# A change to a kernel

A Trainium2 kernel in Tile. Each change is traced through the code before it is run; then its result is given, and at the end why.

## The inputs

From the reference program:

~~~python
D_MODEL = 2048
BATCH = 1
SEQ = 512
DEPTH = 2
MIX_WIDTH = D_MODEL
EPS = 1e-6
BLOCK = 128
NEG = -1e30
SWA_WIDTH = MIX_WIDTH // 2
SWA_HEAD_DIM = 64
SWA_Q_HEADS = SWA_WIDTH // SWA_HEAD_DIM
SWA_KV_HEADS = 2
SWA_GROUP = SWA_Q_HEADS // SWA_KV_HEADS
WINDOW = 128
MLA_WIDTH = MIX_WIDTH - SWA_WIDTH
MLA_V_DIM = 128
MLA_HEADS = MLA_WIDTH // MLA_V_DIM
MLA_NOPE_DIM = 128
MLA_ROPE_DIM = 64
MLA_QK_DIM = MLA_NOPE_DIM + MLA_ROPE_DIM
Q_LORA_RANK = 384
KV_LORA_RANK = 256
ROPE_THETA = 10000.0
A_Q = SWA_Q_HEADS * SWA_HEAD_DIM
A_KV = SWA_KV_HEADS * SWA_HEAD_DIM
A_GATE = SWA_WIDTH
B_GATE = MLA_WIDTH
IN_WIDTH = A_Q + 2 * A_KV + A_GATE + Q_LORA_RANK + KV_LORA_RANK + MLA_ROPE_DIM + B_GATE
kernel_name = "hybrid_swa_sink_alibi_mla_gated_trunk"
_drawn_inputs = setup_inputs
def setup_inputs(seed: int = 0) -> dict:
    key = jax.random.key(seed)
    ks = jax.random.split(key, 11)
    f32 = jnp.float32
    x = jax.random.normal(ks[0], (BATCH, SEQ, D_MODEL), f32)
    attn_norm_g = 1.0 + 0.02 * jax.random.normal(ks[1], (DEPTH, D_MODEL), f32)
    w_in = jax.random.normal(ks[2], (DEPTH, D_MODEL, IN_WIDTH), f32) * D_MODEL ** -0.5
    swa_sinks = 0.5 * jax.random.normal(ks[3], (DEPTH, SWA_Q_HEADS), f32)
    q_a_norm_g = 1.0 + 0.02 * jax.random.normal(ks[4], (DEPTH, Q_LORA_RANK), f32)
    kv_a_norm_g = 1.0 + 0.02 * jax.random.normal(ks[5], (DEPTH, KV_LORA_RANK), f32)
    w_q_b = jax.random.normal(ks[6], (DEPTH, Q_LORA_RANK, MLA_HEADS * MLA_QK_DIM), f32) * Q_LORA_RANK ** -0.5
    w_kv_b = jax.random.normal(ks[7], (DEPTH, KV_LORA_RANK, MLA_HEADS * (MLA_NOPE_DIM + MLA_V_DIM)), f32) * KV_LORA_RANK ** -0.5
    w_out = jax.random.normal(ks[8], (DEPTH, MIX_WIDTH, D_MODEL), f32) * MIX_WIDTH ** -0.5
    final_norm_g = 1.0 + 0.02 * jax.random.normal(ks[9], (D_MODEL,), f32)
    return {"x": x, "attn_norm_g": attn_norm_g, "w_in": w_in, "swa_sinks": swa_sinks,
            "q_a_norm_g": q_a_norm_g, "kv_a_norm_g": kv_a_norm_g, "w_q_b": w_q_b,
            "w_kv_b": w_kv_b, "w_out": w_out, "final_norm_g": final_norm_g}
def setup_inputs(seed=0):
    import zlib
    import numpy as np
    out = dict(_drawn_inputs(seed))
    spreads = {}
    factors = {'attn_norm_g': 7.417,
     'swa_sinks': 11.348,
     'q_a_norm_g': 8.0,
     'kv_a_norm_g': 8.0,
     'final_norm_g': 7.753}
    for name, (base, spread) in spreads.items():
        noise = np.random.default_rng([zlib.crc32(name.encode()), seed]).standard_normal(out[name].shape)
        drawn = base * np.exp(spread * noise) if base else spread * noise
        out[name] = __import__('jax').numpy.asarray(drawn.astype(out[name].dtype))
    for name, factor in factors.items():
        out[name] = (out[name] * factor).astype(out[name].dtype)
    return out
~~~

## The kernel

This version passes the check below. Parts that the changes do not touch are left out, as marked.

~~~python
from contextlib import ExitStack
import numpy as np
import concourse.bass as bass
import concourse.tile as tile
from concourse import mybir
from concourse.masks import make_identity
from concourse._compat import with_exitstack
F32 = mybir.dt.float32
F32R = mybir.dt.float32r
I32 = mybir.dt.int32
AF = mybir.ActivationFunctionType
ALU = mybir.AluOpType
P = 128
D = 2048
S = 512
L = 2
NB = S // P
KT = D // P
EPS = 1e-6
NEG = -1e30
SWA_H = 16
SWA_D = 64
MLA_H = 8
QLR = 384
KVLR = 256
ROPE = 64
MLA_SCALE = 192 ** -0.5
SLOPES = [2.0 ** (-8.0 * (h + 1) / SWA_H) for h in range(SWA_H)]
NBLK = 83
WBUF = 4
RBUF = 3
AHEAD = 3
SAHEAD = (3, 6, 12)
LAG = 14
FETCH = (4, 6)
STORELAG = 26
TDMA = (3, 3, 4)
NWARM = 3
RLEAD = 9
RSTEPS = (8, 3)
BLOCKS = {1: (0, 0), 2: (1, 0), 3: (1, 1)}
SUMS = {5: 0, 6: 1, 7: 2, 4: 3}
STAGE = {1: "A", 7: "E", 5: "B", 6: "B", 2: "D", 4: "D", 3: "C"}
FILLS = ([3, 6, 8, 8, 8, 8, 2, 2, 1, 4], [2, 4, 6, 9, 8, 7, 1, 4, 1, 4])
@with_exitstack
def trunk_kernel(ctx: ExitStack, tc, xT, x, g_in, w_lr, w_in, sinks, g_q, g_kv, w_qn, w_qr, w_kv, w_out, g_fin,
                 cos, sin, dist, tri, cmask, qscale, islope, out):
    nc = tc.nc
    const = ctx.enter_context(tc.tile_pool(name="const", bufs=1))
    blkp = ctx.enter_context(tc.tile_pool(name="blkp", bufs=NBLK))
    wp = ctx.enter_context(tc.tile_pool(name="wp", bufs=WBUF))
    small = ctx.enter_context(tc.tile_pool(name="small", bufs=6))
    rp = ctx.enter_context(tc.tile_pool(name="rp", bufs=1))
    dram = ctx.enter_context(tc.tile_pool(name="dram", bufs=1, space=bass.MemoryType.DRAM))
    psum = ctx.enter_context(tc.tile_pool(name="psum", bufs=8, space=bass.MemoryType.PSUM))
    def blk(dt=F32):
        return blkp.tile([P, S], dt, tag="blk", name="blk")
    def bank():
        return psum.tile([P, S], F32, tag="ps", name="ps")
    def sm4(n=NB):
        return small.tile([P, 8], F32, tag="sm", name="sm", bufs=32)[:, :n]
    def load_const(src, shape, name, eng=None):
        t = const.tile(shape, F32, name=name)
        (eng or nc.gpsimd).dma_start(t, src)
        return t
    g_in_sb = load_const(g_in, [P, L, KT], "g_in_sb", nc.sync)
    ident = const.tile([P, P], F32, name="ident")
    make_identity(nc, ident)
    ones = const.tile([P, P], F32, name="ones")
    nc.vector.memset(ones, 1.0)
    ones_r = const.tile([P, P], F32R, name="ones_r")
    nc.vector.tensor_copy(ones_r, ones)
    warm = const.tile([P, 1], F32, name="warm")
    nc.scalar.activation(warm, ones[:, 0:1], AF.Tanh)
    wsrc = blk()
    nc.vector.memset(wsrc, 0.0)
    wps = bank()
    for _ in range(NWARM):
        nc.tensor.matmul(wps, lhsT=ones, rhs=wsrc, start=True, stop=True)
    g_q_sb = load_const(g_q, [P, L, 3], "g_q_sb")
    g_kv_sb = load_const(g_kv, [P, L, 2], "g_kv_sb")
    dist_sb = load_const(dist, [P, 2 * P], "dist_sb")
    cmask_sb = load_const(cmask, [P, S], "cmask_sb")
    tri_sb = load_const(tri, [P, P], "tri_sb")
    cos_sb = load_const(cos, [P, S], "cos_sb")
    sin_sb = load_const(sin, [P, S], "sin_sb")
    qsc_sb = load_const(qscale, [P, 8], "qsc_sb")
    isl_sb = load_const(islope, [P, SWA_H], "isl_sb")
    sink_sb = load_const(sinks.rearrange("(o l) h -> o (l h)", o=1).broadcast_to([P, L * SWA_H]), [P, L * SWA_H], "sink_sb")
    sdiv_sb = const.tile([P, L, SWA_H], F32, name="sdiv_sb")
    nc.vector.tensor_tensor(out=sdiv_sb, in0=sink_sb.rearrange("p (l h) -> p l h", l=L),
                            in1=isl_sb[:, None, :].broadcast_to([P, L, SWA_H]), op=ALU.mult)
    x_scr = dram.tile([S, D], F32, name="x_scr")
    t_scr = [dram.tile([4, 2, 4, P, 1024], F32, name=f"t_scr{l}") for l in range(L)]
    def split(src, hi, lo):
        nc.scalar.copy(hi, src)
        nc.vector.tensor_tensor(out=lo, in0=src, in1=hi.bitcast(F32), op=ALU.subtract)
    def split_scaled(src, g, hi, lo):
        nc.scalar.activation(hi, src, AF.Copy, scale=g)
        nc.vector.scalar_tensor_tensor(out=lo, in0=src, scalar=g, in1=hi.bitcast(F32), op0=ALU.mult, op1=ALU.subtract)
    def mm3(ps, lh, ll, rh, rl, first, last):
        nc.tensor.matmul(ps, lhsT=lh, rhs=rh, start=first, stop=False)
        nc.tensor.matmul(ps, lhsT=lh, rhs=rl, start=False, stop=False)
        nc.tensor.matmul(ps, lhsT=ll, rhs=rh, start=False, stop=last)
    def load_weight(src, n):
        raw = blk()
        nc.sync.dma_start(raw[:, :n], src)
        return raw, n
    def split_weight(rn):
        raw, n = rn
        hi, lo = blk(F32R), blk(F32R)
        split(raw[:, :n], hi[:, :n], lo[:, :n])
        return hi, lo
    def rsqrt(v, n):
        hx = sm4(n)
        nc.vector.tensor_scalar(out=hx, in0=v, scalar1=-0.5, scalar2=None, op0=ALU.mult)
        sh = small.tile([P, 8], I32, tag="shi", name="shi", bufs=2)[:, :n]
# ... lines 118 to 127 left out
        return y
    def token_sums(ps, col, accs, t0=0, n=NB):
        for tb in range(n):
            for i, a in enumerate(accs):
                nc.tensor.matmul(ps[:, col + tb:col + tb + 1], lhsT=a[:, (t0 + tb) * P:(t0 + tb + 1) * P], rhs=ones[:, 0:1],
                                 start=i == 0, stop=i == len(accs) - 1)
    def spread(r, n=NB):
        rh = small.tile([P, NB], F32R, tag="rh", name="rh", bufs=2)[:, :n]
        nc.vector.tensor_copy(rh, r)
        rl = sm4(n)
        nc.vector.tensor_tensor(out=rl, in0=r, in1=rh.bitcast(F32), op=ALU.subtract)
        ps = bank()
        for i, part in enumerate((rh.bitcast(F32), rl)):
            dg = blk(F32R)[:, :n * P]
            nc.vector.tensor_tensor(out=dg.rearrange("p (t c) -> p t c", c=P),
                                    in0=ident[:, None, :].broadcast_to([P, n, P]),
                                    in1=part[:, :, None].broadcast_to([P, n, P]), op=ALU.mult)
            nc.tensor.matmul(ps[:, :n * P], lhsT=ones_r, rhs=dg, start=i == 0, stop=i == 1)
        return ps
    def square_into(acc, src, first):
        if first:
            nc.scalar.activation(acc, src, AF.Square)
        else:
            sq = blk()[:, :src.shape[1]]
            nc.scalar.activation(sq, src, AF.Square)
            nc.gpsimd.tensor_tensor(out=acc, in0=acc, in1=sq, op=ALU.add)
    def mean_rsqrt(accs, t0=0, n=NB):
        ps = bank()
        token_sums(ps, 0, accs, t0, n)
        v = sm4(n)
        nc.vector.tensor_scalar(out=v, in0=ps[:, :n], scalar1=1.0 / D, scalar2=EPS, op0=ALU.mult, op1=ALU.add)
        return rsqrt(v, n)
    def root_rsqrt(v, n):
        t, y, a, b, y2, hx = (sm4(n) for _ in range(6))
        nc.scalar.activation(t, v, AF.Sqrt)
        nc.vector.tensor_scalar(out=hx, in0=v, scalar1=-0.5, scalar2=None, op0=ALU.mult)
        nc.vector.reciprocal(y, t)
        nc.vector.tensor_tensor(out=a, in0=y, in1=y, op=ALU.mult)
        nc.vector.tensor_tensor(out=b, in0=a, in1=hx, op=ALU.mult)
        nc.vector.scalar_tensor_tensor(out=y2, in0=b, scalar=1.5, in1=y, op0=ALU.add, op1=ALU.mult)
        return y2
    class Piece:
        def __init__(self, src, c, tile_):
            self.src, self.c, self.t = src, c, tile_
            self.hl = None
        def load(self):
            o = (self.c % 2) * 512
            if o == 0:
                raw = wp.tile([P, 1024], F32, tag="wraw", name="wraw", bufs=RBUF)
                nc.sync.dma_start(raw, self.src[self.c // 2])
                self.t.raw = raw
            else:
                raw = self.t.raw
            hi = wp.tile([P, 512], F32R, tag="whi", name="whi")
            lo = wp.tile([P, 512], F32R, tag="wlo", name="wlo")
            split(raw[:, o:o + 512], hi, lo)
            self.hl = (hi, lo)
        def ready(self):
            return all(self.t.acts[self.c * 4 + j] is not None for j in range(4))
        def step(self, j):
            kt = self.c * 4 + j
            hi, lo = self.hl
            s = slice(j * P, (j + 1) * P)
            a = self.t.acts[kt]
            if kt == 0:
                self.t.ps = bank()
            mm3(self.t.ps, hi[:, s], lo[:, s], a[0], a[1], kt == 0, kt == KT - 1)
            if kt == KT - 1:
                self.t.fin(self.t.ps)
        n = 4
        ahead = AHEAD
    class Dense:
        def __init__(self, acts, fin):
            self.acts, self.fin = acts, fin
        def pieces(self, src):
            return [Piece(src, c, self) for c in range(4)]
    class Low:
        n = 1
        ahead = AHEAD
        def __init__(self, l, kt, st, first, last):
            self.l, self.kt, self.st, self.first, self.last = l, kt, st, first, last
        def load(self):
            raw = wp.tile([P, 1024], F32, tag="wraw", name="wraw", bufs=RBUF)
            nc.sync.dma_start(raw[:, :704], w_lr[self.l, self.kt])
            hi, lo, hb, lb = (wp.tile([P, 512], F32R, tag=t, name=t) for t in ("whi", "wlo", "whi", "wlo"))
            split(raw[:, 0:512], hi, lo)
            nc.scalar.copy(hb[:, 0:192], raw[:, 512:704])
            nc.vector.tensor_tensor(out=lb[:, 0:128], in0=raw[:, 512:640], in1=hb[:, 0:128].bitcast(F32), op=ALU.subtract)
            nc.vector.tensor_tensor(out=hb[:, 192:256], in0=raw[:, 640:704], in1=hb[:, 128:192].bitcast(F32), op=ALU.subtract)
            self.hl = (hi, lo, hb, lb)
        def ready(self):
            return self.st["acts"][self.kt] is not None
# ... lines 220 to 232 left out
    class Prod:
        n = 2
        @property
        def ahead(self):
            if self.st.l == L - 1 and self.q in (3, 4):
                return SAHEAD[2]
            return SAHEAD[15 in self.st.ys]
        def __init__(self, st, g, q, k, first, last, toks=(0, 1)):
            self.st, self.g, self.q, self.k, self.first, self.last, self.toks = st, g, q, k, first, last, toks
            self.n = len(toks)
            self.keep = False
        def src(self):
            st, g, kk = self.st, self.g, self.k // 2
            if self.q in BLOCKS:
                a, b = BLOCKS[self.q]
                return w_out[st.l, a, b, g, kk]
            return t_scr[st.l][SUMS[self.q], g, kk]
        def fetch(self):
            o = (self.k % 2) * 512
            self.raw = blk()
            nc.sync.dma_start(self.raw, self.src()[:, o:o + 512])
        def load(self):
            need(self.st, STAGE[self.q], self.k)
            raw = self.raw
            if self.keep or self.k % 2 or self.q == 1 or self.q == 3 and self.st.l == L - 1:
                hi, lo = blk(F32R), blk(F32R)
            else:
                hi = wp.tile([P, 512], F32R, tag="whi", name="whi")
                lo = wp.tile([P, 512], F32R, tag="wlo", name="wlo")
            split(raw, hi, lo)
            self.hl = (hi, lo)
        def ready(self):
            return (self.q, self.k) in self.st.S
        def step(self, j):
            st, s = self.st, self.toks[j]
            new = self.first and self.q != 3
            if new:
                st.acc_ps[self.q, self.g, s] = bank()
            ps = st.acc_ps[5 if self.q == 3 else self.q, self.g, s]
            sh, sl = st.S[self.q, self.k]
            t = slice(s * P, (s + 1) * P)
# ... lines 274 to 280 left out
    class Trans:
        n = 1
        ahead = AHEAD
        def __init__(self, st, kt):
            self.st, self.kt = st, kt
        def load(self):
            pass
        def ready(self):
            while late and not all((t, self.kt // 4) in self.st.xt for t in range(NB)):
                late.pop(0)[1]()
            return True
        def step(self, j):
            st, kt = self.st, self.kt
            c = (kt % 4) * P
            ps = bank()
            for t in range(NB):
                nc.tensor.transpose(ps[:, t * P:(t + 1) * P], st.xt[t, kt // 4][:, c:c + P], identity=ident)
            hi, lo = blk(F32R), blk(F32R)
            split_scaled(ps, g_in_sb[:, st.l, kt:kt + 1], hi, lo)
            st.acts[kt] = (hi, lo)
    stream, marks = [], {}
    pos = {"i": 0, "j": 0, "loaded": 0, "fetched": 0, "n": 0}
    late, tlist = [], [[] for _ in range(L)]
    def later(fn, lag=LAG):
        late.append((pos["n"] + lag, fn))
        late.sort(key=lambda e: e[0])
    def run_late(all_=False):
        while late and (all_ or late[0][0] <= pos["n"]):
            late.pop(0)[1]()
    def sums_after(l, t, n):
        if tlist[l]:
            g = small.tile([P, 1], F32, tag="gate", name="gate", bufs=2)
            tc.keep_in_program_order(nc.gpsimd.tensor_tensor(out=g, in0=t[:, 0:1], in1=t[:, 0:1], op=ALU.add))
        for _ in range(min(n, len(tlist[l]))):
            tc.keep_in_program_order(tlist[l].pop(0)())
    def plan_sums(l):
        def cp(dst, src):
            tlist[l].append(lambda: nc.gpsimd.dma_start(dst, src))
        def add(dst, src):
            tlist[l].append(lambda: nc.gpsimd.dma_start(dst, src, accum_op=ALU.add, max_dma_last_dim=1024))
# ... lines 321 to 338 left out
    def prefetch(upto):
        l = 0 if pos["i"] < marks.get((0, "out"), 1 << 30) else L - 1
        ahead = FETCH[pos["i"] >= marks.get((l, "gb", 7), 1 << 30)]
        while pos["fetched"] < min(upto + ahead, len(stream)):
            it = stream[pos["fetched"]]
            if isinstance(it, Prod):
                it.fetch()
            pos["fetched"] += 1
        while pos["loaded"] < min(upto, len(stream)):
            stream[pos["loaded"]].load()
            pos["loaded"] += 1
    def fill(n):
        while n > 0 and pos["i"] < len(stream):
            it = stream[pos["i"]]
            if pos["j"] == 0:
                prefetch(pos["i"] + 1 + it.ahead)
            if not it.ready():
                return
            it.step(pos["j"])
            n -= 1
            pos["n"] += 1
            run_late()
            pos["j"] += 1
            if pos["j"] == it.n:
                pos["j"] = 0
                pos["i"] += 1
    def drain_to(index):
        while pos["i"] < index:
            before = (pos["i"], pos["j"])
            fill(1)
            assert (pos["i"], pos["j"]) != before
    class Layer:
        pass
    def new_layer(l):
        st = Layer()
        st.l = l
        st.acts = [None] * KT
        st.low = {"acts": st.acts}
        st.ys, st.s12, st.S, st.want, st.done = {}, {}, {}, [], set()
        st.acc_ps, st.a, st.u, st.v, st.xt, st.ot, st.xv, st.m3 = ({} for _ in range(8))
        st.q, st.ga, st.gb, st.w = {}, {}, {}, {}
        return st
    layers = [new_layer(l) for l in range(L)]
    def kv_fin(st, which):
        def fin(ps):
            t = blk()
            nc.vector.tensor_tensor(out=t, in0=ps, in1=st.R, op=ALU.mult)
            st.kv[which] = t
        return fin
    def q_fin(st, p):
        def fin(ps):
            qt = blk()
            nc.vector.scalar_tensor_tensor(out=qt, in0=ps, scalar=qsc_sb[:, p:p + 1], in1=st.R, op0=ALU.mult, op1=ALU.mult)
            r = []
            for e in range(2):
                t = blk(F32R)
                o, x_ = e * 64, (1 - e) * 64
                nc.scalar.copy(t[o:o + 64], qt[o:o + 64])
                nc.vector.tensor_tensor(out=t[x_:x_ + 64], in0=qt[o:o + 64], in1=t[o:o + 64].bitcast(F32), op=ALU.subtract)
                r.append(t)
            st.q[p] = r
        return fin
    def gate_fin(st, d, i):
        def fin(ps):
            gz = blk()
            nc.vector.scalar_tensor_tensor(out=gz, in0=ps, scalar=0.5, in1=st.R, op0=ALU.mult, op1=ALU.mult)
            gt = blk()
            nc.scalar.activation(gt, gz, AF.Tanh)
            nc.vector.scalar_tensor_tensor(out=gt, in0=gt, scalar=1.0, in1=gz, op0=ALU.add, op1=ALU.mult)
            d[i] = gt
        return fin
    H = 256
    def need(st, stage, k):
        if (stage, k) not in st.done and (stage, k) not in st.want:
            if stage in ("B", "C"):
                for i in (k, k + 1):
                    if i < 8 and (stage + "0", i) not in st.done and (stage + "0", i) not in st.want:
                        st.want.append((stage + "0", i))
                        build(st)
            st.want.append((stage, k))
            build(st)
    def build(st):
        for key in list(st.want):
            stage, k = key
            y0, y1 = st.ys.get(2 * k), st.ys.get(2 * k + 1)
            if stage == "A" and y0 is not None:
                hl = blk(F32R)
                split(y0[:, :H], hl[:, :H], hl[:, H:])
                st.S[1, k] = (hl[:, :H], hl[:, H:])
            elif stage == "E" and y0 is not None:
                hl = blk(F32R)
                split(y0[:, H:], hl[:, :H], hl[:, H:])
                st.S[7, k] = (hl[:, :H], hl[:, H:])
            elif stage == "B0" and y0 is not None and y1 is not None:
                s = blk()
                nc.vector.scalar_tensor_tensor(out=s[:, H:], in0=y0[:, H:], scalar=-1.0, in1=y1[:, H:],
                                               op0=ALU.mult, op1=ALU.subtract)
                nc.vector.tensor_tensor(out=s[:, :H], in0=s[:, H:], in1=y0[:, :H], op=ALU.add)
                st.s12[k] = s
            elif stage == "B" and ("B0", k) in st.done:
                hi, lo = blk(F32R), blk(F32R)
                split(st.s12[k], hi, lo)
                st.S[5, k] = (hi[:, :H], lo[:, :H])
                st.S[6, k] = (hi[:, H:], lo[:, H:])
            elif stage == "D" and y1 is not None:
                hi, lo = blk(F32R), blk(F32R)
                split(y1, hi, lo)
                st.S[2, k] = (hi[:, :H], lo[:, :H])
                st.S[4, k] = (hi[:, H:], lo[:, H:])
            elif stage == "C0" and ("B", k) in st.done:
                s = st.s12[k]
                nc.vector.tensor_tensor(out=s[:, H:], in0=s[:, H:], in1=y1[:, :H], op=ALU.add)
            elif stage == "C" and ("C0", k) in st.done:
                s = st.s12[k]
                hl = blk(F32R)
                split(s[:, H:], hl[:, :H], hl[:, H:])
                st.S[3, k] = (hl[:, :H], hl[:, H:])
            else:
                continue
            st.want.remove(key)
            st.done.add(key)
    def put_y(st, j, y):
        if j % 2 == 0:
            nc.vector.tensor_tensor(out=y[:, H:], in0=y[:, :H], in1=y[:, H:], op=ALU.subtract)
        st.ys[j] = y
        build(st)
    def prod_fin(st, g, q, s):
        ps = st.acc_ps[q, g, s] if q != 3 else st.acc_ps[5, g, s]
        key = g, s
        if q in (1, 7):
            t = blk()
            nc.scalar.copy(t, ps)
            (st.a if q == 1 else st.v)[key] = t
        elif q == 5 and st.l == L - 1 and key == (0, 0):
            tc.keep_in_program_order(nc.scalar.activation(warm, ones[:, 0:1], AF.Sqrt))
        elif q == 6:
            u, v, c = blk(), st.v[key], blk()
            st.u[key] = u
            def u_():
                nc.vector.tensor_tensor(out=u, in0=ps, in1=st.a[key], op=ALU.add)
            def v_():
                nc.vector.tensor_tensor(out=v, in0=u, in1=v, op=ALU.add)
            def c_():
                nc.vector.tensor_tensor(out=c, in0=st.acc_ps[5, g, s], in1=v, op=ALU.subtract)
                emit(st, 2 + s, 2 + g, c)
            def ux():
                nc.vector.tensor_tensor(out=u, in0=u, in1=st.xv.pop((s, 2 + g)), op=ALU.subtract)
            def vx():
                nc.vector.tensor_tensor(out=v, in0=v, in1=st.xv.pop((2 + s, g)), op=ALU.add)
            todo = [u_, v_, c_]
            if st.l == L - 1:
                todo += [ux, vx] if g else [ux]
            for n, fn in enumerate(todo):
                if n:
                    later(fn, 2 * n)
                else:
                    fn()
        elif q == 2:
# ... lines 497 to 507 left out
    def xsrc(st, t, f):
        return (x if st.l == 0 else x_scr)[t * P:(t + 1) * P, f * S:(f + 1) * S]
    def emit(st, t, f, c):
        l = st.l
        if not st.ot:
            st.ss = small.tile([P, 4 * NB], F32, tag="ss", name="ss", bufs=2)
        st.ot[t, f] = None
        now = l == L - 1 and (f >= 2 and t < 2 or f == 1 and t >= 2)
        if not now:
            nc.gpsimd.dma_start(c, xsrc(st, t, f), accum_op=ALU.add)
        def store():
            tc.keep_in_program_order(nc.sync.dma_start(x_scr[t * P:(t + 1) * P, f * S:(f + 1) * S], c))
        def rest():
            sq = blk()
            tc.keep_in_program_order(nc.scalar.activation(sq, c, AF.Square, accum_out=st.ss[:, t * 4 + f:t * 4 + f + 1]))
            if l < L - 1:
                layers[l + 1].xt[t, f] = c
                return
            st.ot[t, f] = c
            have = [i for i in range(4) if st.ot.get((t, i)) is not None]
            if t < 2 and f < 2 or t >= 2 and f in (0, 2):
                nc.gpsimd.tensor_tensor(out=c, in0=c, in1=st.gf[f], op=ALU.mult)
            if t == 1 and f == 2:
                later(lambda: nc.vector.tensor_tensor(out=c, in0=c, in1=st.gf[f], op=ALU.mult), 12)
            if t < 2 and have == [0, 1, 2]:
                later(lambda: mean3(st, t), 5 + 5 * t)
            if len(have) == 4:
                finish(st, t)
        if now:
            rest()
        else:
            later(rest)
            if l < L - 1:
                later(store, STORELAG)
    def mean3(st, t):
        s = st.ss[:, t * 4:(t + 1) * 4]
        v, z, h = sm4(1), sm4(1), sm4(1)
        nc.vector.tensor_tensor(out=v, in0=s[:, 0:1], in1=s[:, 1:2], op=ALU.add)
        nc.vector.tensor_tensor(out=v, in0=v, in1=s[:, 2:3], op=ALU.add)
        nc.vector.tensor_scalar(out=z, in0=v, scalar1=1.0 / D, scalar2=EPS, op0=ALU.mult, op1=ALU.add)
        nc.vector.tensor_scalar(out=h, in0=z, scalar1=-0.5, scalar2=None, op0=ALU.mult)
        st.m3[t] = (z, h)
    def finish(st, t):
        s = st.ss[:, t * 4:(t + 1) * 4]
        if t < 2:
            z, h = st.m3[t]
            q, hx, y, a, b, r = (sm4(1) for _ in range(6))
            nc.scalar.activation(q, s[:, 3:4], AF.Sqrt, bias=z, scale=1.0 / D)
            nc.vector.scalar_tensor_tensor(out=hx, in0=s[:, 3:4], scalar=-0.5 / D, in1=h, op0=ALU.mult, op1=ALU.add)
            nc.vector.reciprocal(y, q)
            nc.vector.tensor_tensor(out=a, in0=y, in1=y, op=ALU.mult)
            nc.vector.tensor_tensor(out=b, in0=a, in1=hx, op=ALU.mult)
            nc.vector.scalar_tensor_tensor(out=r, in0=b, scalar=1.5, in1=y, op0=ALU.add, op1=ALU.mult)
        else:
            v, w, z = sm4(2), sm4(1), sm4(1)
            nc.vector.tensor_tensor(out=v, in0=s[:, 0:2], in1=s[:, 2:4], op=ALU.add)
            nc.vector.tensor_tensor(out=w, in0=v[:, 0:1], in1=v[:, 1:2], op=ALU.add)
            nc.vector.tensor_scalar(out=z, in0=w, scalar1=1.0 / D, scalar2=EPS, op0=ALU.mult, op1=ALU.add)
            r = root_rsqrt(z, 1)
        def put(f):
            c = st.ot[t, f]
            if f == 3 or t >= 2 and f == 1 or t == 0 and f == 2:
                nc.vector.scalar_tensor_tensor(out=c, in0=c, scalar=r, in1=st.gf[f], op0=ALU.mult, op1=ALU.mult)
            elif f > 0 or t != 1:
                nc.scalar.activation(c, c, AF.Copy, scale=r)
            else:
                nc.vector.tensor_scalar(out=c, in0=c, scalar1=r, scalar2=None, op0=ALU.mult)
            (nc.scalar if t == 1 and f in (1, 2) else nc.sync).dma_start(out[t * P:(t + 1) * P, f * S:(f + 1) * S], c)
        for n, f in enumerate((3, 0, 1, 2)):
            if t < 2:
                put(f)
            else:
                later(lambda f=f: put(f), 2 + 3 * n)
    def out_items(st):
        def seq(g, q, ks, **kw):
            return [Prod(st, g, q, k, k == 0, k == 7, **kw) for k in ks]
        def both(q):
            return [i for k in range(8) for g in range(2) for i in seq(g, q, [k])]
        r = both(1)
        for q in (7, 5, 6, 2, 4):
            if q == 5:
                r += both(q)
                continue
            for g in range(2):
                r += seq(g, q, range(8))
        tail = seq(0, 3, range(8))
        if st.l < L - 1:
            tail += seq(1, 3, range(8))
            for n, kt in enumerate(range(8)):
                tail.insert(len(tail) - 8 + n, Trans(layers[st.l + 1], kt))
        else:
            h0, h1 = (seq(1, 3, range(8), toks=(s,)) for s in range(2))
            for a, b in zip(h0, h1):
                a.keep = True
                b.load = (lambda a=a, b=b: setattr(b, "hl", a.hl))
                b.fetch = lambda: None
# ... lines 604 to 606 left out
    for l in range(L):
        st = layers[l]
        for kt in range(KT):
            if l > 0 and kt < 8:
                stream.append(Trans(st, kt + 8))
            stream.append(Low(l, kt, st.low, kt == 0, kt == KT - 1))
        marks[l, "low"] = len(stream)
        plan_sums(l)
# ... lines 615 to 619 left out
        for i in range(8):
            if i < 7:
                order.append(("q", i + 1))
            order += [("ga", i), ("gb", i)]
        for kind, i in order:
            fin = q_fin(st, i) if kind == "q" else gate_fin(st, getattr(st, kind), i)
            t = {"q": i, "ga": 10 + i, "gb": 18 + i}[kind]
            stream += Dense(st.acts, fin).pieces(w_in[l, t])
# ... lines 628 to 630 left out
    def low_rank(st):
# ... lines 632 to 634 left out
        for i in range(5):
            c = blk()
            nc.vector.tensor_copy(c, ps[i])
            craw.append(c)
            if i in (0, 3):
                a = blk()
                accs.append(a)
                nc.scalar.activation(a, ps[i], AF.Square)
            else:
                square_into(accs[-1], ps[i], False)
        krp = ps[5]
        kra, krb = blk(), blk()
        nc.scalar.copy(kra[0:64], krp[64:128])
        nc.vector.tensor_tensor(out=kra[0:64], in0=krp[0:64], in1=kra[0:64], op=ALU.add)
        yield
        fps = bank()
        token_sums(fps, 0, accs[0:1])
        token_sums(fps, NB, accs[1:2])
        v8, w8, f8r = sm4(8), sm4(8), sm4(8)
        nc.vector.tensor_tensor(out=v8.rearrange("p (a t) -> p a t", a=2),
                                in0=fps[:, :8].rearrange("p (a t) -> p a t", a=2),
                                in1=st.r2[:, None, :].broadcast_to([P, 2, NB]), op=ALU.mult)
        nc.vector.tensor_scalar(out=w8[:, :4], in0=v8[:, :4], scalar1=1.0 / QLR, scalar2=EPS, op0=ALU.mult, op1=ALU.add)
        nc.vector.tensor_scalar(out=w8[:, 4:], in0=v8[:, 4:], scalar1=1.0 / KVLR, scalar2=EPS, op0=ALU.mult, op1=ALU.add)
        f8 = rsqrt(w8, 8)
        nc.vector.tensor_tensor(out=f8r.rearrange("p (a t) -> p a t", a=2), in0=f8.rearrange("p (a t) -> p a t", a=2),
                                in1=st.r[:, None, :].broadcast_to([P, 2, NB]), op=ALU.mult)
        yield
        chat = []
        for a, (idx, gs) in enumerate(((range(3), g_q_sb), (range(3, 5), g_kv_sb))):
            fp = spread(f8r[:, a * NB:(a + 1) * NB])
            for n, i in enumerate(idx):
                c = craw[i]
                nc.vector.scalar_tensor_tensor(out=c, in0=c, scalar=gs[:, l, n:n + 1], in1=fp, op0=ALU.mult, op1=ALU.mult)
                hi, lo = blk(F32R), blk(F32R)
                split(c, hi, lo)
                chat.append((hi, lo))
        st.qhat, st.kvhat = chat[:3], chat[3:]
        nc.vector.tensor_tensor(out=kra[0:64], in0=kra[0:64], in1=st.R[0:64], op=ALU.mult)
        nc.scalar.copy(krb[0:32], kra[32:64])
        nc.scalar.copy(krb[32:64], kra[0:32])
        nc.vector.tensor_tensor(out=krb[0:64], in0=krb[0:64], in1=sin_sb[0:64], op=ALU.mult)
        nc.vector.tensor_tensor(out=kra[0:64], in0=kra[0:64], in1=cos_sb[0:64], op=ALU.mult)
        nc.vector.tensor_tensor(out=kra[0:64], in0=kra[0:64], in1=krb[0:64], op=ALU.add)
        krh, krl = blk(F32R), blk(F32R)
        for o in (0, 64):
            nc.scalar.copy(krh[o:o + 64], kra[0:64])
            nc.vector.tensor_tensor(out=krl[o:o + 64], in0=kra[0:64], in1=krh[0:64].bitcast(F32), op=ALU.subtract)
        kr0 = blk(F32R)
        nc.scalar.copy(kr0[:, :P], krh[:, :P].bitcast(F32))
        nc.scalar.copy(kr0[:, P:2 * P], krl[:, :P].bitcast(F32))
        st.kr = (krh, krl, kr0)
    def swa_kv(st):
        kt_sb = st.kv["k"]
        st.KH, st.KL = [], []
        for g in range(2):
            kh, kl = blk(F32R), blk(F32R)
            src = kt_sb[g * 64:g * 64 + 64]
            for o in (0, 64):
                nc.scalar.copy(kh[o:o + 64], src)
            for o in (0, 64):
                nc.vector.tensor_tensor(out=kl[o:o + 64], in0=src, in1=kh[g * 64:g * 64 + 64].bitcast(F32), op=ALU.subtract)
            st.KH.append(kh)
            st.KL.append(kl)
        st.K0 = blk(F32R)
        for g in range(2):
            for i, k in enumerate((st.KH[g], st.KL[g])):
                nc.scalar.copy(st.K0[:, g * 256 + i * P:g * 256 + (i + 1) * P], k[:, :P].bitcast(F32))
    def swa_v(st):
        vt_sb = st.kv["v"]
        vps = bank()
        for tb in range(NB):
            nc.tensor.transpose(vps[:, tb * P:(tb + 1) * P], vt_sb[:, tb * P:(tb + 1) * P], identity=ident)
        vt = blk()
# ... lines 709 to 713 left out
        for src, dst in ((vt, st.VS), (df, st.VD)):
            for hb in range(2):
                vs = blk(F32R)
                vv = vs.rearrange("p (b c) -> p b c", c=P)
                split(src[:, hb * 256:(hb + 1) * 256].rearrange("p (b c) -> p b c", c=64), vv[:, :, 0:64], vv[:, :, 64:128])
                dst.append(vv)
    def swa_scores(st, p, e):
        l, g, h = st.l, p // 4, 2 * p + e
# ... lines 722 to 725 left out
        for hb in range(2):
            sp = bank()
            todo = []
            for q2 in range(2):
                qb = hb * 2 + q2
                n = 128 if qb == 0 else 256
                off = 0 if q2 == 0 else (128 if hb == 0 else 256)
                k0 = 0 if qb == 0 else (qb - 1) * P
                o = sp[:, q2 * 256:(q2 + 1) * 256]
                ql = q[:, qb * P:(qb + 1) * P]
                if qb == 0:
                    nc.tensor.matmul(o, lhsT=ql, rhs=st.K0[:, g * 256:(g + 1) * 256], start=True, stop=True)
                    todo.append((qb, n, o, pr[hb][:, off:off + n]))
                    continue
                nc.tensor.matmul(o, lhsT=ql, rhs=st.KH[g][:, k0:k0 + n], start=True, stop=False)
                nc.tensor.matmul(o, lhsT=ql, rhs=st.KL[g][:, k0:k0 + n], start=False, stop=True)
                todo.append((qb, n, o, pr[hb][:, off:off + n]))
            for qb, n, o, pt in todo:
                bias = dist_sb[:, 256 - n:]
                if qb == 0:
                    nc.vector.tensor_tensor(out=pt, in0=o[:, :P], in1=bias, op=ALU.add)
                    o, bias = o[:, P:], pt
                nc.vector.tensor_tensor_reduce(out=pt, in0=o, in1=bias, scale=1.0,
                                               scalar=sdiv_sb[:, l, h:h + 1], op0=ALU.add, op1=ALU.max,
                                               accum_out=mx[:, qb:qb + 1])
                pv.append(pt)
        return pv, mx, pr
    def swa_softmax(st, p, e, pm):
        l, h = st.l, 2 * p + e
        pv, mx, pr = pm
        nb, sm, es, rc = (sm4() for _ in range(4))
        nc.vector.tensor_scalar(out=nb, in0=mx, scalar1=-SLOPES[h], scalar2=None, op0=ALU.mult)
        for qb in range(NB):
            nc.scalar.activation(pv[qb], pv[qb], AF.Exp, bias=nb[:, qb:qb + 1], scale=SLOPES[h],
                                 accum_out=sm[:, qb:qb + 1])
        nc.scalar.activation(es, nb, AF.Exp, bias=sink_sb[:, l * SWA_H + h:l * SWA_H + h + 1])
        nc.vector.tensor_tensor(out=sm, in0=sm, in1=es, op=ALU.add)
        nc.vector.reciprocal(rc, sm)
        c = blk()
        nc.vector.tensor_tensor(out=c[:, P:2 * P], in0=pv[1][:, :P], in1=pv[1][:, P:], op=ALU.add)
        both = pr[1].rearrange("p (q h c) -> p q h c", h=2, c=P)
        nc.vector.tensor_tensor(out=c[:, 2 * P:].rearrange("p (q c) -> p q c", c=P), in0=both[:, :, 0, :],
                                in1=both[:, :, 1, :], op=ALU.add)
        nc.scalar.activation(c[:, :P], pv[0], AF.Copy, scale=rc[:, 0:1])
        c3 = c[:, P:].rearrange("p (q c) -> p q c", c=P)
        nc.vector.tensor_tensor(out=c3, in0=c3, in1=rc[:, 1:, None].broadcast_to([P, 3, P]), op=ALU.mult)
        return c
    def swa_transpose(cs, j):
        tp = bank()
        for n in range(4):
            qb, e = 2 * j + n // 2, n % 2
            nc.tensor.transpose(tp[:, n * P:(n + 1) * P], cs[e][:, qb * P:(qb + 1) * P], identity=ident)
        ch, cl, oh, ol = (blk(F32R) for _ in range(4))
        split(tp, ch, cl)
        for whole, own in ((ch, oh), (cl, ol)):
            nc.vector.tensor_tensor(out=own.rearrange("p (n c) -> p n c", c=P),
                                    in0=whole.bitcast(F32).rearrange("p (n c) -> p n c", c=P),
                                    in1=tri_sb[:, None, :].broadcast_to([P, 4, P]), op=ALU.mult)
        return (oh, ol), (ch, cl)
    def swa_av(st, p, j, pt, yt):
        g = p // 4
        own, whole = pt[j]
        av = bank()
        jobs = []
        for q2 in range(2):
            qb = 2 * j + q2
            w = slice(q2 * 256, (q2 + 1) * 256)
            jobs += [(st.VD, qb, t_, w) for t_ in own]
            if qb > 0:
                jobs += [(st.VS, qb - 1, t_, w) for t_ in whole]
        for n, (v, kb, t_, w) in enumerate(jobs):
            nc.tensor.matmul(av[:, w], lhsT=v[kb // 2][:, (kb % 2) * 2 + g, :], rhs=t_[:, w],
                             start=n == 0, stop=n == len(jobs) - 1, skip_group_check=True)
        tmp = blk()
        nc.scalar.copy(tmp[0:64], av[64:128])
        a4 = av[0:64].rearrange("p (q e c) -> p q e c", e=2, c=P)
        t4 = tmp[0:64].rearrange("p (q e c) -> p q e c", e=2, c=P)
        for e in range(2):
            o = yt[e * 64:e * 64 + 64, j * 256:(j + 1) * 256].rearrange("p (q c) -> p q c", c=P)
            nc.vector.tensor_tensor(out=o, in0=a4[:, :, e, :], in1=t4[:, :, e, :], op=ALU.add)
    def mla_weights(st, h):
        l, hp = st.l, h // 2
        raw = {}
        if h % 2 == 0:
            raw["qr"] = load_weight(w_qr[l, hp], 384)
        raw["qn"] = load_weight(w_qn[l, h], 384)
        if h % 2 == 0:
            raw["k"] = load_weight(w_kv[l, 0, hp], 512)
            raw["v"] = load_weight(w_kv[l, 1, hp], 512)
        for n, rn in raw.items():
            yield
            st.w[n] = split_weight(rn)
    def mla_rope(st):
# ... lines 819 to 830 left out
        for e in range(2):
# ... lines 832 to 834 left out
            nc.vector.tensor_tensor(out=t[x_:x_ + 64], in0=ro[o:o + 64], in1=t[o:o + 64].bitcast(F32), op=ALU.subtract)
            st.qrs.append(t)
    def mla_values(st, t2):
        vh, vl = st.w["v"]
# ... lines 839 to 847 left out
        split(ps, hi, lo)
        st.vtok.append((hi, lo))
    def mla_q(st):
        nh, nl = st.w["qn"]
        ps = bank()
        for k in range(3):
            c = slice(k * P, (k + 1) * P)
            mm3(ps, nh[:, c], nl[:, c], st.qhat[k][0], st.qhat[k][1], k == 0, k == 2)
        qh, ql = blk(F32R), blk(F32R)
        split(ps, qh, ql)
        return qh, ql
    def mla_k(st, e):
        kw = st.w["k"]
        ps = bank()
        for k in range(2):
            c = slice(k * 256 + e * P, k * 256 + (e + 1) * P)
            mm3(ps, kw[0][:, c], kw[1][:, c], st.kvhat[k][0], st.kvhat[k][1], k == 0, k == 1)
        kh, kl = blk(F32R), blk(F32R)
        split(ps, kh, kl)
        k0 = blk(F32R)
        split(ps[:, :P], k0[:, :P], k0[:, P:2 * P])
        return kh, kl, k0
    def mla_proj(st, h, f):
        if h % 2 == 0:
            mla_rope(st)
            fill(f)
        q = mla_q(st)
        fill(f)
        k = mla_k(st, h % 2)
        if h % 2 == 0:
            fill(f)
            mla_values(st, 0)
            fill(f)
            mla_values(st, 1)
        return q + k
    def mla_scores(st, h, qk, e):
# ... lines 884 to 888 left out
        pv = [pa[:, :128], pb[:, :256], pa[:, 128:512], pc]
        for qb in range(NB):
            n = (qb + 1) * P
            c = slice(qb * P, (qb + 1) * P)
            if qb == 0:
# ... lines 894 to 898 left out
                nc.vector.tensor_tensor_reduce(out=pv[0], in0=o[:, P:], in1=pv[0], scale=1.0, scalar=-3e38,
                                               op0=ALU.add, op1=ALU.max, accum_out=mx[:, 0:1])
                continue
            o = bank()[:, :n]
            mm3(o, qh[:, c], ql[:, c], kh[:, :n], kl[:, :n], True, False)
# ... lines 904 to 908 left out
    def mla_softmax(pm):
        pv, mx = pm
        nb, sm, rc = (sm4() for _ in range(3))
        nc.vector.tensor_scalar(out=nb, in0=mx, scalar1=-MLA_SCALE, scalar2=None, op0=ALU.mult)
        for qb in range(NB):
            nc.scalar.activation(pv[qb], pv[qb], AF.Exp, bias=nb[:, qb:qb + 1], scale=MLA_SCALE,
                                 accum_out=sm[:, qb:qb + 1])
        nc.vector.reciprocal(rc, sm)
        for qb in range(NB):
            if qb % 2:
                nc.scalar.activation(pv[qb], pv[qb], AF.Copy, scale=rc[:, qb:qb + 1])
            else:
                nc.vector.tensor_scalar(out=pv[qb], in0=pv[qb], scalar1=rc[:, qb:qb + 1], scalar2=None, op0=ALU.mult)
        return pv
    def mla_transpose(pv):
        r = {}
        for bank_ in ((0,), (1, 3), (2,)):
# ... lines 926 to 928 left out
            for kb in bank_:
                for qb in range(kb, NB):
                    nc.tensor.transpose(tp[:, off + (qb - kb) * P:off + (qb - kb + 1) * P],
                                        pv[qb][:, kb * P:(kb + 1) * P], identity=ident)
                spans.append((kb, off, (NB - kb) * P))
                off += (NB - kb) * P
            th, tl = blk(F32R), blk(F32R)
            split(tp[:, :off], th[:, :off], tl[:, :off])
            for kb, o_, w in spans:
                r[kb] = (th[:, o_:o_ + w], tl[:, o_:o_ + w])
        return r
    def mla_av(st, h, vtok, pt):
        e = h % 2
        av = bank()
        for n, kb in enumerate((0, 1, 3, 2)):
            vh_, vl_ = vtok[kb // 2]
            c = slice((kb % 2) * 256 + e * P, (kb % 2) * 256 + (e + 1) * P)
            mm3(av[:, kb * P:], vh_[:, c], vl_[:, c], pt[kb][0], pt[kb][1], n == 0, n == 3)
        return av
    def gated(av, gt):
        y = blk()
        nc.vector.tensor_tensor(out=y, in0=av, in1=gt, op=ALU.mult)
        return y
    layers[0].acc = blk()
    def load_x(kt):
        xt = blk()
        nc.sync.dma_start(xt, xT[:, kt, :])
        hi, lo = blk(F32R), blk(F32R)
        split_scaled(xt, g_in_sb[:, 0, kt:kt + 1], hi, lo)
        square_into(layers[0].acc, xt, kt == 0)
        layers[0].acts[kt] = (hi, lo)
    for kt in range(KT):
        load_x(kt)
        if kt < 2:
            prefetch(kt + 1)
        elif kt % 2:
            drain_to(kt // 2)
    for l in range(L):
        st = layers[l]
        def residual_rms():
            if l == 0:
                r = mean_rsqrt([st.acc])
            else:
                s = layers[l - 1].ss.rearrange("p (t f) -> p t f", f=4)
                s2, s1, v = sm4(8), sm4(), sm4()
                s2v = s2.rearrange("p (t f) -> p t f", f=2)
                nc.vector.tensor_tensor(out=s2v, in0=s[:, :, 0:2], in1=s[:, :, 2:4], op=ALU.add)
                nc.vector.tensor_tensor(out=s1, in0=s2v[:, :, 0], in1=s2v[:, :, 1], op=ALU.add)
                nc.vector.tensor_scalar(out=v, in0=s1, scalar1=1.0 / D, scalar2=EPS, op0=ALU.mult, op1=ALU.add)
                r = rsqrt(v, NB)
            fill(RSTEPS[l])
            rps = spread(r)
            st.R = rp.tile([P, S], F32, tag="R", name="R")
            nc.scalar.copy(st.R, rps)
            st.r = r
            st.r2 = sm4()
            nc.vector.tensor_tensor(out=st.r2, in0=r, in1=r, op=ALU.mult)
        if l > 0:
            drain_to(marks[l, "low"] - RLEAD)
            residual_rms()
        drain_to(marks[l, "low"])
        lr = low_rank(st)
        wg = mla_weights(st, 0)
        next(lr)
        if l == 0:
            fill(4)
            residual_rms()
        drain_to(marks[l, "k"])
        swa_kv(st)
        next(wg)
        fill(4)
        next(lr)
        drain_to(marks[l, "v"])
        next(wg)
        fill(4)
        swa_v(st)
        fill(2)
        next(lr, None)
        next(wg)
        fill(3)
        next(wg)
        fill(3)
        next(wg, None)
        drain_to(marks[l, "q", 0])
        fill(4)
        qk = mla_proj(st, 0, 3)
        fill(2)
        for i in range(8):
            e2 = i % 2
            F = FILLS[e2]
            wg = mla_weights(st, i + 1) if i < 7 else iter(())
            next(wg, None)
            pm0 = swa_scores(st, i, 0)
            sums_after(l, pm0[1], TDMA[0])
            fill(F[0])
            pm1 = swa_scores(st, i, 1)
            sums_after(l, pm1[1], TDMA[1])
            c0 = swa_softmax(st, i, 0, pm0)
            fill(F[1])
            c1 = swa_softmax(st, i, 1, pm1)
            mpm = mla_scores(st, i, qk, e2)
            sums_after(l, mpm[1], TDMA[2])
            vtok = st.vtok
            fill(F[2])
            mla_softmax(mpm)
            pt = [swa_transpose((c0, c1), 0)]
            fill(F[3])
            pt.append(swa_transpose((c0, c1), 1))
            fill(F[4])
            next(wg, None)
            yt = blk()
            swa_av(st, i, 0, pt, yt)
            fill(F[5])
            next(wg, None)
            swa_av(st, i, 1, pt, yt)
            drain_to(marks[l, "ga", i])
            y = blk()
            nc.vector.tensor_tensor(out=y, in0=yt, in1=st.ga.pop(i), op=ALU.mult)
            put_y(st, 2 * i, y)
            fill(F[6])
            next(wg, None)
            mpt = mla_transpose(mpm[0])
            fill(F[7])
            next(wg, None)
            if i < 7:
                qk = mla_proj(st, i + 1, F[8])
                fill(F[9])
            av = mla_av(st, i, vtok, mpt)
            drain_to(marks[l, "gb", i])
            put_y(st, 2 * i + 1, gated(av, st.gb.pop(i)))
            st.q.pop(i)
        if l == L - 1:
            st.gf = []
            for f in range(4):
                t = blk()
                nc.sync.dma_start(t, g_fin[f * S:(f + 1) * S].rearrange("(o c) -> o c", o=1).broadcast_to([P, S]))
                st.gf.append(t)
            for t, f in ((0, 2), (1, 2), (0, 3), (1, 3), (2, 1), (3, 1)):
                xt = blk()
                nc.sync.dma_start(xt, xsrc(st, t, f))
                st.xv[t, f] = xt
        drain_to(marks[l, "out"])
        if l == L - 1:
# ... lines 1072 to 1093 left out
def _layout(x, attn_norm_g, w_in, swa_sinks, q_a_norm_g, kv_a_norm_g, w_q_b, w_kv_b, w_out, final_norm_g):
    c = np.ascontiguousarray
    def tiles(w):
        n = w.shape[2] // P
        return c(w.reshape(L, 2, 8, P, n, P).transpose(0, 4, 1, 3, 2, 5).reshape(L, n, 2, P, 8 * P))
# ... lines 1099 to 1104 left out
    return {
        "xT": c(x.reshape(S, KT, P).transpose(2, 1, 0)),
        "x": c(x.reshape(S, D)),
        "g_in": c(attn_norm_g.reshape(L, KT, P).transpose(2, 0, 1)),
        "w_lr": c(w_in[:, :, 2304:3008].reshape(L, KT, P, 704)),
        "w_in": tiles(full),
        "sinks": c(swa_sinks),
# ... lines 1112 to 1119 left out
def kernel(**inputs):
# ... lines 1121 to 1126 left out
    for name, a in arrays.items():
        feed[f"in_{name}"] = a
        args.append(nc.dram_tensor(f"in_{name}", a.shape, mybir.dt.from_np(a.dtype), kind="ExternalInput").ap())
    out = nc.dram_tensor("out_x", (S, D), F32, kind="ExternalOutput").ap()
# ... lines 1131 to 1136 left out
~~~

## The check

Each version is built for the chip and then run in the instruction-level simulator with its race detector on. The run must end, and the outputs must be finite and agree with the reference within bounds. A version can fail by a data race, a semaphore race, a deadlock, NaN or inf, wrong values, a read of memory that it has not written, or a refusal by the build. The simulator fills memory that was never written with NaN and refuses most reads of bytes that still belong to an earlier tile. Tile gives a tile its slot at its first write; tiles of one tag take their slots in the order in which the code first writes them, while other ready work may be reordered; a deadlock over slots is found when the kernel is built.

## Change 1, to the kernel above

~~~diff
--- before.py
+++ after.py
@@ -26,7 +26,7 @@
 ROPE = 64
 MLA_SCALE = 192 ** -0.5
 SLOPES = [2.0 ** (-8.0 * (h + 1) / SWA_H) for h in range(SWA_H)]
-NBLK = 83
+NBLK = 74
 WBUF = 4
 RBUF = 3
 AHEAD = 3
~~~

### Trace

1. The diff has one hunk. `NBLK = 83` becomes `NBLK = 74`. It alters only `blkp = ctx.enter_context(tc.tile_pool(name="blkp", bufs=NBLK))`, so tag "blk" has nine fewer slots of [P, 512], 2 KiB per partition each. No shape, index, PSUM bank or semaphore is named.

2. Space: 83 x 2 KiB = 166 KiB falls to 148 KiB. The pool shrinks by 18 KiB, so a refusal for lack of space is not a question here.

3. Can fewer slots give stale data? Tile gives a slot at the first write and releases it only after all accessors. Reuse stays ordered, and no read changes. That leaves one question: is there a point in code order where 74 slots are all held by tiles whose last use needs a later "blk" tile?

4. Tiles held through the head loop, early trip (layer 0, i = 0):
 - `st.acts[kt] = (hi, lo)` for 16 kt: 32. Every `Dense` piece up to gb 7 reads them, and `gate_fin` and `q_fin` allocate more blk tiles.
 - `chat.append((hi, lo))` for 3 + 2 blocks: 10.
 - `st.kr = (krh, krl, kr0)`: 3.
 - `st.KH`, `st.KL`, `st.K0`: 2 + 2 + 1 = 5.
 - `st.VS`, `st.VD`, two each: 4.

 The sum is 54. The y tiles come on top: `put_y(st, 2 * i, y)` and `put_y(st, 2 * i + 1, ...)` add two per trip. They stay in `st.ys`, because `build` acts only on keys put in `st.want` by `need`, which `Prod.load` calls in the output phase. Early trips have few of these, so 74 can suffice there.

5. Middle trip, i = 3, at `mla_proj(st, 4, ...)`: y0 to y6 are held, 7 tiles, and `KH[0]` and `KL[0]` had their last reader in `swa_scores(st, 3, 1)`, giving 54 - 2 + 7 = 59. Head 4's weights, rope, q and k add about a dozen, so the count is already above 70.

6. Trip i = 5, at `qk = mla_proj(st, i + 1, F[8])` for head 6. The y tiles are y0 to y10, which is 11, so 52 + 11 = 63. The tiles of `q_fin` for p = 6 (`r.append(t)` twice) come ahead of ga 5 in `order` and are read by `swa_scores(st, 6, ...)` later: 65. `mla_rope` appends two `st.qrs`: 67. `mla_q` gives qh, ql: 69. `mla_k` gives kh, kl, k0: 72. `st.w["k"]` hi and lo must also live until head 7's `mla_k(st, 1)`: 74. Then `mla_values` writes two (hi, lo) pairs into `st.vtok`, four more: 78. Gate tiles that the stream finished early come on top.

7. Could reordering free some of these? The old vtok (4) and mpt (6) go away through `mla_av(st, i, vtok, mpt)`, which needs only a PSUM bank, so they are left out of the count. qr, qn and v weights are released by matmuls alone and are left out too. The rest cannot leave:
 - The acts need the remaining q, ga and gb tiles with their `blk()` in fin.
 - `KH[1]`, `KL[1]`, `K0`, V and q6 need the `pr` and `c` tiles and later ones of the next trip.
 - kr, qrs and head 6's q and k need the score tiles of `mla_scores`.
 - kvhat and qhat need head 7's projections, behind `split_weight` tiles of head 7.
 - The y tiles need the `split` tiles of stages A to E.

 All those tiles are first written after the vtok tiles in code order.

8. Does 78 agree with the passing constant? 78 plus gb 5 (1) and possibly q7 (2) is 81, so 83 at most. That fits the old `NBLK` with little to spare. The constant was near the need, not a loose ceiling.

9. Parts of `mla_rope`, `mla_values`, `low_rank` and `step` are left out. The printed lines already show the counted tiles: `st.qrs.append(t)` under `for e in range(2)`, and `st.vtok.append((hi, lo))` with `mla_av` reading `vtok[kb // 2]` for both kb halves. The excess over 74 is four before the gate tiles, so an error of a tile or two would not close it.

10. Last trip, i = 7: no further projection runs, so chat and the weights are gone, but y grows to 16, and the `Prod` prefetch near the end adds raw, hi and lo tiles. This place may be tight too, but it is reached after the trip in step 6.

11. Forecast: at the latest in trip i = 5 of layer 0, a blk tile of `mla_k` or `mla_values` asks for a slot while all 74 are held by tiles whose last readers wait behind it. The wait closes on itself on every schedule, and the build should report a deadlock over slots. Wrong values and races are not reached.

Verdict before the run: it deadlocks (chance of passing: 5 in 100).

### Result

The version deadlocked.

~~~text
DeadlockException: Deadlock detected!
Tile blk_2632 (needed by I-2636, InstTensorTensor from kernel.py::781) is waiting for a slot of tag 'blk' (without tag= or offset=, a tile's tag is its name) of pool 'blkp' (bufs=74); all of that tag's slots are held by blk_1043, blk_1046, blk_1049, blk_1052, blk_1079, blk_1080, blk_1084, blk_1085, blk_1089, blk_1090, blk_1105, blk_1106, blk_1110, blk_1111, blk_1120, blk_1121, blk_1126, blk_122, blk_123, blk_140, blk_141, blk_160, blk_161, blk_169, blk_170, blk_1734, blk_1849, blk_2212, blk_2222, blk_2223, blk_223, blk_224, blk_2295, blk_232, blk_233, blk_2337, blk_2340, blk_2356, blk_2357, bl [cut]
Tile whi_2877 (needed by I-2879, InstTensorCopy from kernel.py::96) is waiting for a slot of tag 'whi' (without tag= or offset=, a tile's tag is its name) of pool 'wp' (bufs=4); all of that tag's slots are held by whi_2715, whi_2747, whi_2765, whi_2830.
Tile wraw_3160 (needed by I-3161, InstDMACopy from kernel.py::177) is waiting for a slot of tag 'wraw' (without tag= or offset=, a tile's tag is its name) of pool 'wp' (bufs=3); all of that tag's slots are held by wraw_2875, wraw_2993, wraw_3113.
If the tiles on a line above must be live at the same time, raise bufs= for their tag or give some of them another tag.
  line 1131, in kernel: with tile.TileContext(nc) as tc:
~~~

## Why change 1 failed

Another version passed the same check. Against the failing version (the hunks that bear on the fault; 7 others are left out):

~~~diff
--- before.py
+++ after.py
@@ -26,7 +26,7 @@
 ROPE = 64
 MLA_SCALE = 192 ** -0.5
 SLOPES = [2.0 ** (-8.0 * (h + 1) / SWA_H) for h in range(SWA_H)]
-NBLK = 74
+NBLK = 83
 WBUF = 4
 RBUF = 3
 AHEAD = 3
~~~

The rule comes from the message and the check's text: all slots of tag `blk` are held, tiles of one tag are first written in code order, so the next first write waits. The change cut `NBLK = 83` to `NBLK = 74`.

The blocked instruction, I-2636, is an InstTensorTensor at the `own` multiply of `swa_transpose`: blk_2632 is one of `oh`, `ol`. The gaps among the held ids suggest trip i = 2 of layer 0 (likely; the list is cut).

A count there: acts 32, `chat` 10, `st.kr` 3, K tiles 5, `st.VS` and `st.VD` 4, making 54. y0 to y3 give 58; `pa`, `pb`, `pc` 61; `st.vtok` 65; the kept `st.w["k"]` pair 67; the `st.qrs` tile for the odd head 68; the two tiles of the next q, which the stream has already finished, 70 (blk_2337 and blk_2340 in the list are likely these); the finished `ga` tile 71; the raw `qn` weight of head 3 72; `ch` and `cl` of the first call 74. `c0` and `c1` are likely free by then, because the transposes of both calls write only PSUM. So the tile that waits is likely `oh` of the first call. The `pa`, `pb`, `pc` and vtok tiles are let go only through `mla_transpose` and `mla_av`, whose PSUM tiles come in their tag after the `av` of `swa_av`, and that `av` is first written by a matmul that reads `oh`. The wait cannot end. The `whi` and `wraw` lines are likely stalls of the weight stream behind it.

Restoring `NBLK = 83` gives the nine slots back, which cures the cycle; the same `swa_transpose` allocations then fit.

On a chip. The build stops while the instructions are being ordered, so no program exists and nothing reaches a chip.

The trace in hindsight. The cause, too few `blk` slots held by long-lived tiles, was right; step 4's sum of 54 and step 7's order argument carried it, but the peak was misplaced. Step 4's "Early trips have few of these, so 74 can suffice there" is false: on the likely trip i = 2 the count is 54 + 4 + 14 = 72 before the first `swa_transpose` call, and its four tiles ask for 76. Step 11's "a blk tile of `mla_k` or `mla_values`" is false: the message names the `own` multiply. Step 5's "about a dozen" and step 8's "83 at most" rested on guesses, the latter with no tally of the peak inside a trip. The result settles that 74 is too few; step 10's last trip was not reached.

To carry over. When a shared tag's `bufs` is cut, count live tiles at each allocation inside an early loop trip, including the attention tiles waiting for later transposes, not only where the slowly growing list is longest.
